# A change to a kernel

A Trainium2 kernel in raw Bass for eight cores. Each change is traced through the code before it is run; then its result is given, and at the end why.

## The inputs

From the reference program:

~~~python
D_MODEL = 1024
BATCH = 8
SEQ = 8192
DEPTH = 1
DEC_BATCH = 16
DEC_SEQ = 32
PAST_LEN = 2048
CHUNK = 64
SGU_CHUNK = 128
N_SGU_HEADS = 4
SGU_WIDTH = D_MODEL // 2
SGU_HEAD_DIM = SGU_WIDTH // N_SGU_HEADS
N_CONV_GROUPS = 4
CONV_WIDTH = D_MODEL // 2
CONV_K = 3
MIX_WIDTH = SGU_WIDTH + CONV_WIDTH
IN_PROJ = 2 * SGU_WIDTH + 3 * CONV_WIDTH
N_MEM = 256
N_MEM_HEADS = 4
MEM_HEAD_DIM = D_MODEL // N_MEM_HEADS
D_FF = -(-8 * D_MODEL // (3 * 256)) * 256
ALPHA = (2.0 * DEPTH) ** 0.25
BETA = (8.0 * DEPTH) ** -0.25
LN_EPS = 1e-5
kernel_name = 'hybrid_sgu_shortconv_memxattn_step'
def setup_inputs(seed: int = 0) -> dict:
    key = jax.random.key(seed)
    ks = iter(jax.random.split(key, 40))
    nrm = lambda shape, scale: jax.random.normal(next(ks), shape, jnp.float32) * scale
    gain = lambda shape: 1.0 + nrm(shape, 0.01)
    L = DEPTH
    return {
        'x_prompt': nrm((BATCH, SEQ, D_MODEL), 1.0),
        'x_sample': nrm((DEC_BATCH, DEC_SEQ, D_MODEL), 1.0),
        'cache_mem_k': nrm((L, DEC_BATCH, N_MEM, N_MEM_HEADS, MEM_HEAD_DIM), 1.0),
        'cache_mem_v': nrm((L, DEC_BATCH, N_MEM, N_MEM_HEADS, MEM_HEAD_DIM), BETA),
        'state_conv': nrm((L, DEC_BATCH, CONV_K - 1, CONV_WIDTH), 1.0),
        'mem_prompt': nrm((BATCH, N_MEM, D_MODEL), 1.0),
        'w_in': nrm((L, D_MODEL, IN_PROJ), D_MODEL ** -0.5),
        'sgu_ln_g': gain((L, N_SGU_HEADS, SGU_HEAD_DIM)),
        'sgu_ln_b': nrm((L, N_SGU_HEADS, SGU_HEAD_DIM), 0.01),
        'w_s': nrm((L, N_SGU_HEADS, SGU_CHUNK, SGU_CHUNK), SGU_CHUNK ** -0.5),
        'b_s': gain((L, N_SGU_HEADS, SGU_CHUNK)),
        'w_conv': nrm((L, CONV_K, CONV_WIDTH), CONV_K ** -0.5),
        'w_out': nrm((L, MIX_WIDTH, D_MODEL), BETA * MIX_WIDTH ** -0.5),
        'ln_mix_g': gain((L, D_MODEL)),
        'ln_mix_b': nrm((L, D_MODEL), 0.01),
        'w_q': nrm((L, D_MODEL, D_MODEL), D_MODEL ** -0.5),
        'w_mem_k': nrm((L, D_MODEL, D_MODEL), D_MODEL ** -0.5),
        'w_mem_v': nrm((L, D_MODEL, D_MODEL), BETA * D_MODEL ** -0.5),
        'w_mem_o': nrm((L, D_MODEL, D_MODEL), BETA * D_MODEL ** -0.5),
        'ln_mem_g': gain((L, D_MODEL)),
        'ln_mem_b': nrm((L, D_MODEL), 0.01),
        'w_gate': nrm((L, D_MODEL, D_FF), D_MODEL ** -0.5),
        'w_up': nrm((L, D_MODEL, D_FF), D_MODEL ** -0.5),
        'w_down': nrm((L, D_FF, D_MODEL), BETA * D_FF ** -0.5),
        'ln_ffn_g': gain((L, D_MODEL)),
        'ln_ffn_b': nrm((L, D_MODEL), 0.01),
    }
~~~

## The kernel

This version passes the check below. Parts that the changes do not touch are left out, as marked.

~~~python
import contextlib
import heapq
import numpy as np
import concourse.bass as bass
import concourse.mybir as mybir
from concourse.bass_utils import run_bass_kernel_spmd
F32 = mybir.dt.float32
BF16 = mybir.dt.bfloat16
FP16 = mybir.dt.float16
AF = mybir.ActivationFunctionType
ALU = mybir.AluOpType
D = 1024
DFF = 2816
NF = DFF // 128
# ... lines 15 to 17 left out
TT = 512
# ... lines 19 to 49 left out
    def bitcast(self, *a, **k):
        return View(self.lease, self.steps + (("bitcast", a, k),))
# ... lines 52 to 83 left out
        self.dma = stream is not None
# ... lines 85 to 88 left out
        self.nbytes = nbytes
# ... lines 90 to 95 left out
        self.table = table
        self.leases = []
class Sched:
# ... lines 99 to 107 left out
    def op(self, eng, fn, reads=(), writes=(), dma=None, dur=0.1, nbytes=0, pkt=8, table=None, dprio=0.0):
        o = Op(eng, fn, dma, dur, self.prio + dprio, nbytes, pkt, len(self.ops), table)
        reads, writes = flat(reads), flat(writes)
        deps = []
        for b in reads:
            deps.extend(b.writers)
            if b.excl:
                deps.extend(r for r in b.readers if r.eng != eng)
        for b in writes:
            deps.extend(b.writers)
            deps.extend(b.readers)
        seen = set()
        for d in deps:
            if d is o or id(d) in seen:
                continue
            seen.add(id(d))
            o.deps.append(d)
        for b in reads:
            b.readers.append(o)
        for b in writes:
            if b.readers:
                b.writers = [o]
                b.readers = []
            else:
                b.writers.append(o)
        for b in {id(b): b for b in list(reads) + list(writes)}.values():
            if b.lease is not None:
                b.lease.ops.append(o)
                o.leases.append(b.lease)
        self.ops.append(o)
        return o
# ... lines 139 to 162 left out
    def order(self):
# ... lines 164 to 168 left out
        dma = {"t": 0.0, "v": 0}
        table = None
# ... lines 171 to 237 left out
        while ev:
            t, _, kind, x = heapq.heappop(ev)
            if kind == 2:
# ... lines 241 to 243 left out
            if kind == 0:
                e = x.eng
                heapq.heappush(ready[e], (x.prio, x.seq, x))
            else:
                e = x
                if kind == 1:
# ... lines 250 to 259 left out
            elif e == "tensor":
                skip, o = [], None
                while ready[e]:
                    c = heapq.heappop(ready[e])
                    got = choose(c[2], t)
                    if got is not None:
                        o = c[2]
                        break
# ... lines 268 to 274 left out
            if e == "scalar" and o.table is not None and table is not None and o.table != table:
                same = [c for c in ready[e] if c[2].table in (None, table) and c[0] < o.prio + 0.25]
                if same:
                    c = min(same)
                    ready[e].remove(c)
                    heapq.heapify(ready[e])
# ... lines 281 to 287 stand in the diff
                occ = o.dur
                if e == "scalar" and o.table is not None:
                    if table is not None and o.table != table:
                        occ += 1.4
                    table = o.table
                o.fin = t + occ
# ... lines 294 to 298 left out
            push(t + occ, 1, e)
# ... lines 300 to 305 left out
    def emit(self, final_wait_eng="sync"):
# ... lines 307 to 319 left out
        for e in QUEUES:
            for o in q[e]:
                best = {}
                dmadeps = {}
                for d in o.deps:
                    if d.dma:
                        if d.cnt > dmadeps.get(d.stream, 0):
# ... lines 327 to 342 left out
        with contextlib.ExitStack() as st:
# ... lines 344 to 346 left out
            for e in QUEUES:
# ... lines 348 to 350 left out
                def body(eng, ops=ops, e=e):
# ... lines 352 to 354 left out
                    for o in ops:
                        for pe_, d in o.best.items():
                            if waited.get(pe_, 0) < d.sig:
                                eng.wait_ge(sems[pe_], d.sig)
                                waited[pe_] = d.sig
                        for s, c in o.dmadeps.items():
                            if dwaited.get(s, 0) < c:
# ... lines 362 to 368 left out
                    if e == final_wait_eng:
                        for s, c in total.items():
                            if dwaited.get(s, 0) < c:
                                eng.wait_ge(dsems[s], c)
                getattr(block, e)(body)
A_PIECES = ["in_v"] + ["in_c%d" % m for m in range(4)] + ["out0", "out1"]
B_PIECES = ["gu%d" % j for j in range(NF // 2)] + ["d%d_%d" % (h, k) for h in range(2) for k in range(3)]
# ... lines 376 to 382 stand in the diff
def piece_cols(name):
    return 3072 if name in ("d0_2", "d1_2") else 4096
def build(NT, debug=False):
    nc = bass.Bass("TRN2", target_bir_lowering=False)
    SEQ = NT * TT
    def din(name, shape, dt=F32):
        return nc.dram_tensor(name, shape, dt, kind="ExternalInput").ap()
    def dout(name, shape, dt=F32):
        return nc.dram_tensor(name, shape, dt, kind="ExternalOutput").ap()
# ... lines 392 to 400 left out
    small = din("small", [128, 36])
# ... lines 402 to 408 left out
    mk_o = dout("mem_k_prompt", [256, D])
    mv_o = dout("mem_v_prompt", [256, D])
    cvp_o = dout("conv_prompt", [128, 8])
# ... lines 412 to 420 stand in the diff
        banks = [st.enter_context(nc.psum_tensor("bank%d" % i, [128, 512], F32)) for i in range(8)]
        S = Sched(nc, banks, {"A": range(8), "B": range(8)})
        op = S.op
        B = {}
        def buf(name, excl=False):
            if name not in B:
                B[name] = Buf(name, excl)
            return B[name]
        NRA, NU = 3, 16
        ra = [T("ra%d" % i, [128, 4096], BF16) for i in range(NRA)]
        rb = T("rb", [128, NU * 1024], BF16)
# ... lines 432 to 434 left out
        F2 = T("F2", [128, 8, TT], FP16)
        hT = T("hT", [128, NF, TT], BF16)
        NXB = 3
        xb = [T("xb%d" % i, [128, D], BF16) for i in range(NXB)]
        vh = T("vh", [128, 4, 512], BF16)
# ... lines 440 to 442 left out
        NSG = 4
        sg = [T("sg%d" % i, [128, TT], F32) for i in range(NSG)]
# ... lines 445 to 451 left out
        ident16 = T("ident16", [128, 128], FP16)
        WT = T("WT", [128, 4, 128], BF16)
        WTS = T("WTS", [64, 4, 64], BF16)
        smallT = T("smallT", [128, 36], F32)
        halo_p = T("halo_p", [128, 4, 2], F32)
        mhalf = T("mhalf", [128, 4], F32)
        NST = 11
# ... lines 459 to 461 left out
        rs = [T("rs%d" % i, [128, 4], F32) for i in range(NST)]
        nm = [T("nm%d" % i, [128, 4], F32) for i in range(NST)]
# ... lines 464 to 467 left out
        FS0, FS1 = [early[:, 2560 + i * 512:3072 + i * 512].rearrange("p (k n) -> p k n", k=8) for i in range(2)]
        FS2 = early[:, 2048:2560].bitcast(FP16).rearrange("p (k n) -> p k n", k=8)
        hS = early[:, 3584:4992].rearrange("p (f n) -> p f n", f=NF)
# ... lines 471 to 476 stand in the diff
            return View(le), Buf("bank", True, le)
        def c_mm(n, cols):
            return n * max(0.056, (cols + 6) / 2400.0)
# ... lines 480 to 483 left out
        def V(fn, reads, writes, cols, **k):
            return op("vector", fn, reads, writes, dur=c_v(cols), **k)
        def A(fn, reads, writes, cols, **k):
            return op("scalar", fn, reads, writes, dur=c_a(cols), **k)
        def P(fn, reads, writes, dur, **k):
            return op("gpsimd", fn, reads, writes, dur=dur, **k)
        def MM(items, reads, writes, cols):
            items = list(items)
# ... lines 492 to 497 left out
        def rot(name, n):
            i = ctr.get(name, 0)
            ctr[name] = i + 1
            return i % n
        rctr = {"A": 0, "B": 0}
# ... lines 503 to 513 stand in the diff
            if r == "B":
                us = units(4, 4)
                return us[0], rb[:, us[0] * 1024:us[0] * 1024 + 4096], tuple(buf("ringB%d" % u) for u in us)
            while (r, rctr[r] % NRA) in pinned:
                rctr[r] += 1
            i = rctr[r] % NRA
            rctr[r] += 1
            return i, ra[i], buf("ringA%d" % i)
        def store(name, src, b, stream, nco=4096):
            dst = wsc[sidx[name]]
# ... lines 524 to 540 stand in the diff
                   dma="r%s%d" % (r, i), nbytes=256 * nco, dprio=dprio)
            else:
                src = wp[widx[name]]
                to = dst[:].bitcast(FP16) if gu else dst
                op("gpsimd", lambda e: e.dma_start(out=to[:, 0:nco], in_=src[:, 0:nco]), [], [b],
                   dma="f%s%d" % (r, i), nbytes=512 * nco, pkt=16, dprio=dprio)
                if t == 0:
                    buf("ld_" + name).writers = [S.ops[-1]]
# ... lines 549 to 564 stand in the diff
        P(lambda e: e.memset(ident[:], 0.0), [], [buf("ident")], 0.3)
        P(lambda e: e.affine_select(out=ident[:], in_=ident[:], compare_op=ALU.not_equal, fill=1.0, base=0,
                                    pattern=[[-1, 128]], channel_multiplier=1), [buf("ident")], [buf("ident")], 0.5)
        P(lambda e: e.tensor_copy(out=ident16[:], in_=ident[:]), [buf("ident")], [buf("ident16")], 0.3)
        P(lambda e: e.memset(halo_p[:], 0.0), [], [buf("halo_p")], 0.3)
        P(lambda e: e.memset(WTS[:], 0.0), [], [buf("WTS")], 0.3)
        op("sync", lambda e: e.dma_start(out=smallT[:], in_=small), [], [buf("small")], dma="c0", nbytes=1 << 14)
        op("sync", lambda e: e.dma_start(out=tmp[0][:], in_=wsT.rearrange("j h i -> j (h i)")), [], [buf("tmp0")], dma="c1", nbytes=1 << 18)
        op("sync", lambda e: e.dma_start(out=sg[0][:], in_=bsr.to_broadcast([128, 512])), [], [buf("sg0")], dma="c2", nbytes=1 << 18)
        for z in range(2):
            op("gpsimd", lambda e, z=z: e.dma_start(out=WTS[z * 32:(z + 1) * 32, :, z * 32:(z + 1) * 32], in_=wsT_s),
               [], [buf("WTS")], dma="c3", nbytes=1 << 15)
        def load_xt(t):
            op("gpsimd", lambda e: e.dma_start(out=F0[:], in_=xpT[:, t]), [], [buf("F0_%d" % s) for s in range(4)],
               dma="xt", nbytes=1 << 21, pkt=16, dprio=-0.7)
        def load_x_rows(c, s):
            op("gpsimd", lambda e: e.dma_start(out=c.x[s], in_=xp[c.t * TT + s * 128:c.t * TT + (s + 1) * 128, :]),
               [], c.bx[s][:1], dma="xr%d_%d" % (c.t, s), nbytes=1 << 19, pkt=4)
        def flip_x(c, s):
            j = rot("xb", NXB)
            V(lambda e: e.tensor_copy(out=xb[j][:], in_=c.x[s]), c.bx[s][:1], [buf("xb%d" % j)], 1024)
            flip(xb[j][:], buf("xb%d" % j), 128, 8, c.F0[:, :, s * 128:(s + 1) * 128], buf(c.pre + "F0_%d" % s), c.pl)
        def load_x(t, after=()):
            i = t % 2
            op("sync", lambda e: e.dma_start(out=xbuf[i][:], in_=xp[t * TT:(t + 1) * TT, :].rearrange("(s p) d -> p s d", p=128)),
               after, [buf("x%d_%d" % (i, s)) for s in range(4)], dma="x%d" % i, nbytes=1 << 21, pkt=4, dprio=-0.1)
        def load_ln(i, after):
            op("sync", lambda e: e.dma_start(out=lng[i][:], in_=ln_g[i].to_broadcast([128, D])), after, [buf("lng%d" % i)],
               dma="cg%d" % i, nbytes=1 << 19, pkt=4)
            op("sync", lambda e: e.dma_start(out=lnb[i][:], in_=ln_b[i].to_broadcast([128, D])), after, [buf("lnb%d" % i)],
               dma="cb%d" % i, nbytes=1 << 19, pkt=4)
        V(lambda e: e.memset(tmp[0][64:128, :].rearrange("p (h i) -> p h i", h=4)[:, :, 0:64], 0.0), [buf("tmp0")], [buf("tmp0")], 256)
        V(lambda e: e.tensor_copy(out=WT[:], in_=tmp[0][:].rearrange("p (h i) -> p h i", h=4)), [buf("tmp0")], [buf("WT")], 512)
        V(lambda e: e.memset(sg[1][:, 0:128], 1.0), [], [buf("sg1")], 128)
        bk, bb = bank("A")
        MM([(bk[:], sg[1][:, 0:128], tmp[0][:], True, True)], [buf("sg1"), buf("tmp0")], [bb], 2048)
        for h in range(4):
            V(lambda e, h=h, bk=bk: e.scalar_tensor_tensor(
                out=biasT[:, h, :], in0=bk[:, h * 128:(h + 1) * 128], scalar=smallT[:, 4 + h:5 + h],
                in1=sg[0][:, h * 128:(h + 1) * 128], op0=ALU.mult, op1=ALU.add), [bb, buf("small"), buf("sg0")], [buf("biasT")], 128)
        bk, bb = bank("A")
        MM([(bk[:], sg[1][0:32, 0:128], tmp[0][0:32, :], True, True)], [buf("sg1"), buf("tmp0")], [bb], 2048)
        for h in range(4):
            V(lambda e, h=h, bk=bk: e.scalar_tensor_tensor(
                out=biasS[:, h, :], in0=bk[:, h * 128:h * 128 + 32], scalar=smallT[:, 4 + h:5 + h],
                in1=sg[0][:, h * 128:h * 128 + 32], op0=ALU.mult, op1=ALU.add), [bb, buf("small"), buf("sg0")], [buf("biasS")], 32)
        def rsqrt_stats(i, SP, n):
            V(lambda e: e.tensor_scalar(out=ve[i][0:SP, 0:n], in0=mv[i][0:SP, 0:n, 1], scalar1=EPS, scalar2=None, op0=ALU.add),
              [buf("mv%d" % i)], [buf("ve%d" % i)], 4)
            P(lambda e: e.tensor_tensor(out=rs[i][0:SP, 0:n], in0=ve[i][0:SP, 0:n], in1=mhalf[0:SP, 0:n], op=ALU.pow),
              [buf("ve%d" % i), buf("mhalf")], [buf("rs%d" % i)], 1.5)
        def sgu_v(bk, bb, SP, emit_out):
            i = 8 + rot("st", 2)
            for h in range(4):
                V(lambda e, h=h: e.bn_stats(out=stat[i][0:SP, h, :], in_=bk[0:SP, h * 128:(h + 1) * 128]),
                  [bb], [buf("stat%d" % i)], 128)
            for h in range(4):
                V(lambda e, h=h: e.bn_aggr(out=mv[i][0:SP, h, :], in_=stat[i][0:SP, h, :]),
# ... lines 623 to 628 left out
        def resid(bk, bb, xv, bx, half, SP, i):
            sl = slice(half * 512, (half + 1) * 512)
# ... lines 631 to 633 left out
        def ln_apply(xv, bx, SP, li, i):
# ... lines 635 to 637 left out
            V(lambda e: e.scalar_tensor_tensor(out=xv, in0=xv, scalar=mv[i][0:SP, 0, 0:1], in1=lng[li][0:SP, :],
                                               op0=ALU.subtract, op1=ALU.mult), bx + [buf("mv%d" % i), buf("lng%d" % li)], bx, 1024)
            V(lambda e: e.scalar_tensor_tensor(out=xv, in0=xv, scalar=rs[i][0:SP, 0:1], in1=lnb[li][0:SP, :],
                                               op0=ALU.mult, op1=ALU.add), bx + [buf("rs%d" % i), buf("lnb%d" % li)], bx, 1024)
        def flip(src, b_src, SP, n, dst, b_dst, pl, own=(), ty=BF16):
# ... lines 643 to 645 left out
            unit, b_unit = (ident, "ident") if ty is BF16 else (ident16, "ident16")
            def fn(e):
                for c in range(n):
                    i_ = e.transpose(pv[:, c * W:(c + 1) * W], src[:, c * 128:(c + 1) * 128], unit[0:SP, 0:SP])
                return i_
            op("tensor", fn, [b_src, buf(b_unit)], [bb], dur=0.07 * n)
            A(lambda e: e.activation(out=dst, in_=pv[:, 0:n * W].rearrange("p (c i) -> p c i", c=n), func=AF.Copy), [bb], [b_dst] + list(own), n * W)
        def to_feature(xv, bx, SP, dst, b_dst, on_pe, pl="A", ty=BF16, own=()):
            j = rot("xb", NXB)
            row = xb[j][0:SP, :].bitcast(ty)
            A(lambda e: e.activation(out=row, in_=xv, func=AF.Copy), bx, [buf("xb%d" % j)], 1024)
            if on_pe:
                flip(row, buf("xb%d" % j), SP, 8, dst, b_dst, pl, own, ty)
            else:
                op("scalar", lambda e: e.dma_start_transpose(out=dst, in_=row), [buf("xb%d" % j)], [b_dst],
                   dma="tr%d" % j, nbytes=1 << 19, pkt=4)
        class Tile:
            pass
        def prompt_tile(t):
# ... lines 665 to 667 left out
            c.pre, c.F0, c.F1, c.vh, c.hold, c.pl = "", F0, F1, vh, False, "A"
# ... lines 669 to 673 left out
        def in_proj_v(c, rg, brg, parts=None):
            parts = parts or [(0, 8, brg)]
            if c.sample:
# ... lines 677 to 680 left out
                def out(i, h):
                    A(lambda e: e.activation(out=tmp[1][0:64, h * 128:(h + 1) * 128], in_=bk[0:64, h * 128:(h + 1) * 128],
                                             func=AF.Identity, scale=rs[i][0:64, h:h + 1], bias=nm[i][0:64, h:h + 1]),
                      [bb, buf("rs%d" % i), buf("nm%d" % i)], [buf("tmp1")], 128)
                sgu_v(bk, bb, 64, out)
                A(lambda e: e.activation(out=vS[:], in_=tmp[1][0:64, :], func=AF.Copy), [buf("tmp1")], [buf("vS")], 512)
                V(lambda e: e.tensor_tensor(out=tmp[1][0:64, :], in0=tmp[1][0:64, :], in1=xin[0][0:64, :], op=ALU.mult),
                  [buf("tmp1"), buf("xin0")], [buf("tmp1")], 512)
                V(lambda e: e.tensor_tensor(out=tmp[1][0:64, :], in0=tmp[1][0:64, :], in1=xin[1][0:64, :], op=ALU.add),
                  [buf("tmp1"), buf("xin1")], [buf("tmp1")], 512)
                op("sync", lambda e: e.dma_start(out=sv_o, in_=tmp[1][0:64, :]), [buf("tmp1")], [], dma="o_sv", nbytes=1 << 17)
                return
            for s in range(4):
                bk, bb = bank(c.pl)
                for k0, k1, bp in parts:
                    MM([(bk[:], c.F0[:, k, s * 128:(s + 1) * 128], rg[:, k * 512:(k + 1) * 512], k == 0, k == 7) for k in range(k0, k1)],
                       [buf(c.pre + "F0_%d" % s), brg, bp], [bb], 512)
# ... lines 698 to 704 stand in the diff
            if c.sample:
                FT, bF, n, nseg, L = FS0, [buf("FS0")], 64, 2, 32
                bk, bb = bank(c.pl)
                MM([(bk[:, g * 64:(g + 1) * 64], rg[:, k * 512 + g * 128:k * 512 + (g + 1) * 128], FT[:, k, :], k == 0, k == 7)
                    for g in range(4) for k in range(8)], bF + [brg], [bb], 64)
                pxin, pgc, pgb, pu = [(bk[:, g * 64:(g + 1) * 64], bb) for g in range(4)]
                dst, b_dst = FS1, [buf("FS1_%d" % (4 + m)), buf("FS1_%d" % m)]
                gain, bias = None, biasS[:, m, None, :]
            else:
                FT, bF, n, nseg, L = c.F0, [buf(c.pre + "F0_%d" % s) for s in range(4)], TT, 1, TT
                dst, b_dst = c.F1, [buf(c.pre + "F1_%d" % (4 + m)), buf(c.pre + "F1_%d" % m)]
# ... lines 716 to 721 left out
            j = rot("cx", 2)
            xs_ = xin[j][:, 0:n]
            cx3 = cx[j][:, 0:nseg * (L + 2)].rearrange("p (g l) -> p g l", g=nseg)
            ac = xs_
            ac3 = ac.rearrange("p (g l) -> p g l", g=nseg)
            bxi, bcx = buf("xin%d" % j), buf("cx%d" % j)
            bac = bxi
            A(lambda e: e.activation(out=xs_, in_=pxin[0], func=AF.Copy), [pxin[1]], [bxi], n)
            if c.sample:
                A(lambda e: e.activation(out=cx3[:, :, 0:2], in_=smallT[:, 20 + 4 * m:24 + 4 * m].rearrange("p (b r) -> p b r", b=2), func=AF.Copy),
                  [buf("small")], [bcx], 4)
            else:
                A(lambda e: e.activation(out=cx3[:, 0, 0:2], in_=halo_p[:, m, :], func=AF.Copy), [buf("halo_p%d" % m), buf("halo_p")], [bcx], 2)
                pgc = proj(1)
            V(lambda e: e.tensor_tensor(out=cx3[:, :, 2:2 + L], in0=pgc[0].rearrange("p (g l) -> p g l", g=nseg),
                                        in1=xs_.rearrange("p (g l) -> p g l", g=nseg), op=ALU.mult), [pgc[1], bxi], [bcx], n)
            if c.sample:
                A(lambda e: e.activation(out=hal_s[:, 4 * m:4 * m + 4].rearrange("p (b r) -> p b r", b=2), in_=cx3[:, :, L:L + 2], func=AF.Copy),
# ... lines 740 to 746 stand in the diff
            if not c.sample:
                pgb = proj(2)
            V(lambda e: e.tensor_tensor(out=dst[:, 4 + m, :], in0=pgb[0], in1=ac, op=ALU.mult), [pgb[1], bac], [b_dst[0]], n)
            bk, bb = bank(c.pl)
            if c.sample:
                MM([(bk[:, 0:64], vS[:, m * 128:(m + 1) * 128], WTS[:, m, :], True, True)], [buf("vS"), buf("WTS")], [bb], 64)
                t_ = tmp[0][:, 0:64]
                V(lambda e: e.scalar_tensor_tensor(out=t_.rearrange("p (g l) -> p g l", g=2), in0=bk[:, 0:64].rearrange("p (g l) -> p g l", g=2),
                                                   scalar=smallT[:, m:m + 1], in1=bias.to_broadcast([128, 2, 32]), op0=ALU.mult, op1=ALU.add),
                  [bb, buf("small"), buf("biasS")], [buf("tmp0")], 64)
                V(lambda e: e.tensor_tensor(out=dst[:, m, :], in0=t_, in1=pu[0], op=ALU.mult), [buf("tmp0"), pu[1]], [b_dst[1]], 64)
                return
            MM([(bk[:, s * 128:(s + 1) * 128], c.vh[:, s, m * 128:(m + 1) * 128], WT[:, m, :], True, True) for s in range(4)],
               [buf(c.pre + "vh%d" % s) for s in range(4)] + [buf("WT")], [bb], 128)
            k = rot("tmp", 2)
            V(lambda e: e.scalar_tensor_tensor(out=tmp[k][:].rearrange("p (s i) -> p s i", s=4), in0=bk[:].rearrange("p (s i) -> p s i", s=4),
                                               scalar=smallT[:, m:m + 1], in1=biasT[:, m, None, :].to_broadcast([128, 4, 128]),
                                               op0=ALU.mult, op1=ALU.add), [bb, buf("small"), buf("biasT")], [buf("tmp%d" % k)], 512)
            pu = proj(3)
            V(lambda e: e.tensor_tensor(out=dst[:, m, :], in0=tmp[k][:], in1=pu[0], op=ALU.mult), [buf("tmp%d" % k), pu[1]], [b_dst[1]], 512)
        def out_half(c, half, rg, brg, li):
            if c.sample:
# ... lines 769 to 771 left out
                src, b_src = ((FS1, [buf("FS1_%d" % k) for k in range(8)]), (FSq, [buf("FSq0"), buf("FSq1")]))[li]
                MM([(bk[0:64, :], src[:, k, :], rg[:, k * 512:(k + 1) * 512], k == 0, k == 7) for k in range(8)], b_src + [brg], [bb], 512)
                resid(bk, bb, xS[:], [buf("xS0"), buf("xS1")], half, 64, c.st)
                if half == 1:
                    ln_apply(xS[:], [buf("xS0"), buf("xS1")], 64, li, c.st)
                    d_, b_ = ((FS0, "FS0"), (FS2, "FS2"))[li]
                    to_feature(xS[:], [buf("xS0"), buf("xS1")], 64, d_[:], buf(b_), True, "B", FP16 if li else BF16, [buf("vS")] if li else [])
                return
            for s in range(4):
                bk, bb = bank("A")
                MM([(bk[:], c.F1[:, k, s * 128:(s + 1) * 128], rg[:, k * 512:(k + 1) * 512], k == 0, k == 7) for k in range(8)],
                   [buf(c.pre + "F1_%d" % k) for k in range(8)] + [brg], [bb], 512)
# ... lines 784 to 790 left out
        def to_tile(c, s, li):
            d_, b_ = ((F0, "F0_%d"), (F2, "F2_%d"))[li]
            to_feature(c.x[s], c.bx[s][:1], 128, d_[:, :, s * 128:(s + 1) * 128], buf(b_ % s), c.t < T_DMA, "B" if li else "A", FP16 if li else BF16)
        def scores(c, hp, rg, brg):
            for h in (2 * hp, 2 * hp + 1):
                for ch in (2 * h, 2 * h + 1):
# ... lines 797 to 800 left out
                    A(lambda e, bk=bk, ch=ch: e.activation(out=F1[:, ch, :], in_=bk[:], func=AF.Exp, scale=1.0 / 16.0),
                      [bb], [buf("F1_%d" % ch)], 512, table="exp")
                norm_p(F1, "F1_", h, TT)
        def norm_p(FT, bn, h, n):
            bk, bb = bank("A")
            MM([(bk[:, 0:n], ones_bf[:], FT[:, 2 * h + mc, :], mc == 0, mc == 1) for mc in range(2)],
               [buf("ones"), buf(bn + str(2 * h)), buf(bn + str(2 * h + 1))], [bb], n)
            A(lambda e: e.activation(out=rden[:, 0:n], in_=bk[:, 0:n], func=AF.Ln), [bb], [buf("rden")], n, table="exp")
            A(lambda e: e.activation(out=rden[:, 0:n], in_=rden[:, 0:n], func=AF.Exp, scale=-1.0), [buf("rden")], [buf("rden")], n, table="exp")
            for mc in range(2):
# ... lines 811 to 817 stand in the diff
                bk, bb = bank("A")
                MM([(bk[:, g * 64:(g + 1) * 64], rg[:, plain(g // 2, g % 2, k)], FS2[:, k, :], k == 0, k == 7)
                    for g in range(4) for k in range(8)], [buf("FS2"), brg], [bb], 64)
                i = rot("sg", NSG)
                A(lambda e: e.activation(out=sg[i][:, 0:128], in_=bk[:, 0:128], func=AF.Silu), [bb], [buf("sg%d" % i)], 128, table="silu")
                V(lambda e: e.tensor_tensor(out=hS[:, 2 * j:2 * j + 2, :], in0=bk[:, 128:256].rearrange("p (f n) -> p f n", f=2),
                                            in1=sg[i][:, 0:128].rearrange("p (f n) -> p f n", f=2), op=ALU.mult),
                  [bb, buf("sg%d" % i)], [buf("hS")], 128)
                return
            for f2 in range(2):
                bks = []
                for g in range(2):
                    bk, bb = bank("B")
# ... lines 831 to 834 left out
                i = rot("sg", NSG)
                f = 2 * j + f2
                A(lambda e, bg=bg, i=i: e.activation(out=sg[i][:], in_=bg[:], func=AF.Silu), [bbg], [buf("sg%d" % i)], 512, table="silu")
                V(lambda e, bu=bu, i=i, f=f: e.tensor_tensor(out=hT[:, f, :], in0=bu[:], in1=sg[i][:], op=ALU.mult),
                  [bbu, buf("sg%d" % i)], [buf("hT%d" % f)], 512)
        def weight_sums(j, rg, brg):
            i, raw, b = slot("B")
            w = [rg[:, i_ * 1024:(i_ + 1) * 1024] for i_ in range(4)]
            a11, a12, a22, a21 = w
            dst = raw[:].bitcast(FP16)
# ... lines 845 to 851 stand in the diff
        def row_sums(first):
            t1, t3, t4 = TB
            own = [buf(n) for n in EARLY] if first else []
            b11, b12, b21, b22 = F2[:, 0:4, H1], F2[:, 0:4, H2], F2[:, 4:8, H1], F2[:, 4:8, H2]
            for o_, x_, y_, r_, w_ in ((t1, b12, b11, F2b, [buf("T1")] + own), (t3, b22, b12, F2b[2:], [buf("T3")] + own),
                                       (b12, b22, t1, F2b[2:] + [buf("T1")], F2b[2:]), (t4, b21, b12, F2b, [buf("T4")] + own)):
                V(lambda e, o_=o_, x_=x_, y_=y_: e.tensor_tensor(out=o_, in0=x_, in1=y_, op=ALU.subtract), r_, w_, 512)
        def gate_up_7(c, j, w):
            t1, t3, t4 = TB
            b11, t2, b21, b22 = F2[:, 0:4, H1], F2[:, 0:4, H2], F2[:, 4:8, H1], F2[:, 4:8, H2]
            (a11, ba11), (a12, ba12), (a22, ba22) = [w["gu", i] for i in range(3)]
            (s1, bs1), (s2, bs2), (s3, bs3), (s4, bs4) = [w["gs", i] for i in range(4)]
            (ba, bba), (bb, bbb) = bank("B"), bank("B")
            def prod(bk, w, x, reads, writes, first):
                items = [(bk[:, f * 256:(f + 1) * 256], w[:, k * 256 + f * 128:k * 256 + (f + 1) * 128], x[:, k, :], first and f == 0 and k == 0)
                         for f in range(2) for k in range(4)]
                def fn(e):
                    for o_, l_, r_, s_ in items:
# ... lines 870 to 894 stand in the diff
                if kp == 0:
                    if half == 0:
                        c.st = 10
                    c.dbk = bank("A")
                bk, bb = c.dbk
                MM([(bk[0:64, :], hS[:, k, :], rg[:, (k - k0) * 512:(k - k0 + 1) * 512], k == 0, k == NF - 1) for k in range(k0, k1)],
                   [buf("hS"), brg], [bb], 512)
                if kp == 2:
                    bx = [buf("xS0"), buf("xS1")]
                    resid(bk, bb, xS[:], bx, half, 64, c.st)
                    if half == 1:
                        ln_apply(xS[:], bx, 64, 2, c.st)
                        op("sync", lambda e: e.dma_start(out=ys, in_=xS[:]), bx, [], dma="o_s", nbytes=1 << 18)
                return
            if kp == 0:
                c.dbk = [bank("B") for _ in range(4)]
            for s in range(4):
                bk, bb = c.dbk[s]
                MM([(bk[:], hT[:, k, s * 128:(s + 1) * 128], rg[:, (k - k0) * 512:(k - k0 + 1) * 512], k == 0, k == NF - 1) for k in range(k0, k1)],
                   [buf("hT%d" % k) for k in range(k0, k1)] + [brg], [bb], 512)
                if kp == 2:
                    bx = c.bx[s]
                    resid(bk, bb, c.x[s], bx, half, 128, 4 + s)
                    if half == 1:
                        ln_apply(c.x[s], bx[:1], 128, 2, 4 + s)
                        op("sync", lambda e, s=s: e.dma_start(out=c.y[s], in_=c.x[s]), bx[:1], [], dma="y%d_%d" % (c.t % 2, s), nbytes=1 << 19, pkt=4)
        fv = F2.rearrange("p f n -> p (f n)").bitcast(BF16)
        hv = hT.rearrange("p f n -> p (f n)")
# ... lines 923 to 926 left out
        VT = vh.rearrange("p s n -> p (s n)").rearrange("p (k m) -> p k m", k=8)
# ... lines 928 to 931 left out
        def fill(name):
            r = "B" if name == "n1" else "A"
            i, dst, b = slot(r)
            pinned.update((r, i + n) for n in range(4 if r == "B" else 1))
            mslot[name] = (dst, b, i)
            return dst, b
        def evac(dst, src, bb, b_dst, cols, i):
            if i % 2 or i == 4:
                A(lambda e: e.activation(out=dst, in_=src, func=AF.Copy), [bb], [b_dst], cols)
            else:
                V(lambda e: e.tensor_copy(out=dst, in_=src), [bb], [b_dst], cols)
        def mem_proj(pn, half, dsto, dT, b_dT, own=()):
            rg, brg = piece("B", "%s%d" % (pn, half), 0, 0.0)
            for mc in range(2):
                bk, bb = bank("B")
                MM([(bk[:], memT[:, k, mc * 128:(mc + 1) * 128], rg[:, k * 512:(k + 1) * 512], k == 0, k == 7) for k in range(8)],
                   [buf("memT"), brg], [bb], 512)
                j = rot("sg", NSG)
                V(lambda e, bk=bk, j=j: e.tensor_copy(out=sg[j][:], in_=bk[:]), [bb], [buf("sg%d" % j)], 512)
                op("scalar", lambda e, j=j, mc=mc: e.dma_start(
                    out=dsto[mc * 128:(mc + 1) * 128, half * 512:(half + 1) * 512], in_=sg[j][:]), [buf("sg%d" % j)], [],
# ... lines 953 to 956 left out
        def fold_m(hp):
            rg, brg = piece("B", "qT%d" % hp, 0, 0.0)
            dst, b_dst = fill("m%d" % hp)
# ... lines 960 to 966 left out
        def fold_n(half, rg, brg):
            dst, b_dst = fill("n%d" % half)
# ... lines 969 to 999 left out
        def run_A(tiles, t):
            def at(f):
# ... lines 1002 to 1032 left out
        def first_A(cS, c, c1):
            def at(f):
# ... lines 1035 to 1082 left out
            for half in range(2):
                at(0.28 + 0.05 * half)
                mem_proj("mk", half, mk_o, KT, buf("KT%d" % half))
            for half in range(2):
                at(0.38 + 0.05 * half)
                fold_m(half)
            for half in range(2):
                at(0.53 + 0.05 * half)
                mem_proj("mv", half, mv_o, VT, buf("VT%d" % half), [buf("vh%d" % s) for s in range(4)])
            for hp in range(2):
                at(0.6 + 0.1 * hp)
                scores(c, hp, *mslot["m%d" % hp][0:2])
            at(0.71)
            for s in range(4):
                to_tile(c1, s, 0)
            at(0.61)
            for i in range(2):
                op("gpsimd", lambda e, i=i: e.dma_start(out=KS[i], in_=kT[1 + i]), [], [buf("KS%d" % i)] + [buf("qF0_%d" % s) for s in range(4)],
                   dma="k%d" % (1 + i), nbytes=1 << 20)
            for half in range(2):
                at(0.63 + 0.05 * half)
                sample_q(half)
                sample_scores(half)
            at(0.69)
            for i in range(2):
                op("gpsimd", lambda e, i=i: e.dma_start(out=VS[i], in_=vS_in[i]), [], [buf("VS%d" % i)] + [buf("qF1_%d" % k) for k in range(8)],
                   dma="k%d" % (3 + i), nbytes=1 << 20)
            sample_pv()
            for half in range(2):
                at(0.73 + 0.06 * half)
                rg, brg = piece("B", "mo%d" % half, 0, 0.0)
# ... lines 1114 to 1125 left out
        def run_B(tiles, t):
            n = NF // 2
            for j in range(n):
                S.prio = t + 1.0 + 0.6 * j / n
                if j == 7:
                    pinned.clear()
                name = "gu%d" % j
                if t > T_SUMS:
                    w = cell_units(j)
                else:
                    rg, brg = piece("B", name, t)
                    if t < T_SUMS:
                        for c in tiles:
                            gate_up(c, j, rg, brg)
                        continue
# ... lines 1141 to 1147 stand in the diff
                for kp in range(3):
                    S.prio = t + 1.6 + 0.2 * half + 0.06 * kp
                    rg, brg = piece("B", "d%d_%d" % (half, kp), t)
                    for c in tiles:
# ... lines 1152 to 1154 left out
        cS.pl = "B"
        cS.t = -1
        for t in range(NT):
            tiles = [prompt_tile(t)]
            if t == 0:
                S.prio = -1.0
                op("gpsimd", lambda e: e.dma_start(out=FS0[:], in_=xsT), [], [buf("FS0")], dma="xst", nbytes=1 << 17, pkt=1, dprio=-0.55)
                op("sync", lambda e: e.dma_start(out=xin[0][0:64, :], in_=sgg_i.to_broadcast([64, 512])), [], [buf("xin0")], dma="c4", nbytes=1 << 17)
                op("sync", lambda e: e.dma_start(out=xin[1][0:64, :], in_=sgb_i.to_broadcast([64, 512])), [], [buf("xin1")], dma="c5", nbytes=1 << 17)
                c1 = prompt_tile(1)
                c1.pre, c1.F0, c1.F1, c1.vh, c1.hold, c1.pl = "q", F0e, F1e, vhe, True, "B"
# ... lines 1166 to 1192 left out
def make_in_maps(inputs, NT):
    f = lambda a: np.ascontiguousarray(np.asarray(a, dtype=np.float32))
    w_in = f(inputs["w_in"][0])
    def kpn(w):
        k, n = w.shape
        return w.reshape(k // 128, 128, n).transpose(1, 0, 2).reshape(128, -1)
    pieces = np.zeros((len(W_PIECES), 128, 4096), np.float32)
    def put(name, w):
        a = kpn(w)
# ... lines 1202 to 1206 left out
    for h in range(2):
        sl = slice(h * 512, (h + 1) * 512)
        put("out%d" % h, f(inputs["w_out"][0])[:, sl])
        put("mk%d" % h, f(inputs["w_mem_k"][0])[:, sl])
        put("mv%d" % h, f(inputs["w_mem_v"][0])[:, sl])
        put("mo%d" % h, f(inputs["w_mem_o"][0])[:, sl])
        put("qT%d" % h, wqT[sl, :])
        put("q%d" % h, f(inputs["w_q"][0])[:, sl])
        for k in range(3):
            put("d%d_%d" % (h, k), f(inputs["w_down"][0])[k * 1024:(k + 1) * 1024, sl])
# ... lines 1217 to 1223 stand in the diff
    w_s = f(inputs["w_s"][0])
    shared = {
        "w_pieces": pieces,
        "w_s_t": np.ascontiguousarray(w_s.transpose(2, 0, 1)),
# ... lines 1228 to 1237 left out
    for c in range(NCORES):
# ... lines 1239 to 1250 left out
        m["small"] = np.ascontiguousarray(np.concatenate([small0, sc.reshape(2, 2, 4, 128).transpose(3, 2, 0, 1).reshape(128, 16)], axis=1))
        in_maps.append(m)
    return in_maps
def run(inputs, NT):
    nc = _get_nc(NT)
    in_maps = make_in_maps(inputs, NT)
    res = run_bass_kernel_spmd(nc, in_maps, core_ids=list(range(NCORES)))
# ... lines 1258 to 1269 left out
~~~

## The check

Each version is built for the chip and then run in the instruction-level simulator with its race detector on. The run must end, and the outputs must be finite and agree with the reference within bounds. A version can fail by a data race, a semaphore race, a deadlock, NaN or inf, wrong values, a read of memory that it has not written, or a refusal by the build. The simulator fills memory that was never written with NaN and refuses most reads of bytes that still belong to an earlier tile.

## Change 1, to the kernel above

~~~diff
--- before.py
+++ after.py
@@ -281,7 +281,7 @@
                     heapq.heappush(ready[e], (o.prio, o.seq, o))
                     o = c[2]
             if o.dma:
-                occ = 1.0 if e == "gpsimd" else 0.08
+                occ = {"gpsimd": 1.0, "scalar": 1.25}.get(e, 0.08)
                 rings[e].append([o.nbytes, t + occ + 0.6, o])
                 dma_step(t)
             else:
@@ -376,7 +376,6 @@
 PRE_PIECES = ["mk0", "mk1", "mv0", "mv1", "qT0", "qT1", "q0", "q1", "mo0", "mo1"]
 W_PIECES = A_PIECES + PRE_PIECES + B_PIECES
 KV_PIECES = ["m0", "m1", "n0", "n1"]
-SUM_PIECES = ["gs%d" % j for j in range(NF // 2)]
 STORE_AT = {"in_v": 2, "in_c0": 2, "in_c1": 2, "in_c2": 2, "in_c3": 2, "out0": 2, "out1": 2}
 STORE_AT.update({"gu%d" % j: j % 2 for j in range(NF // 2)})
 STORE_AT.update({"d%d_%d" % (h, k): 1 for h in range(2) for k in range(3)})
@@ -412,9 +411,10 @@
     cvs_o = dout("conv_sample", [128, 16])
     sv_o = dout("sgu_v_sample", [64, 512])
     widx = {n: i for i, n in enumerate(W_PIECES)}
-    SP_PIECES = A_PIECES + B_PIECES + KV_PIECES + SUM_PIECES
+    SP_PIECES = A_PIECES + B_PIECES + KV_PIECES
     sidx = {n: i for i, n in enumerate(SP_PIECES)}
     wsc = nc.dram_tensor("wsc", [len(SP_PIECES), 128, 4096], BF16, kind="Internal").ap()
+    wcell = nc.dram_tensor("wcell", [NF // 2, 128, 7168], BF16, kind="Internal").ap()
     with contextlib.ExitStack() as st:
         def T(name, shape, dt):
             return st.enter_context(nc.sbuf_tensor(name, shape, dt))
@@ -471,6 +471,7 @@
         EARLY = ["xS0", "xS1", "vS", "FS0", "FS2", "hS", "kst0", "kst1"] + ["FS1_%d" % k for k in range(8)]
         TB = [early[:, i * 1024:(i + 1) * 1024].bitcast(FP16).rearrange("p (k n) -> p k n", k=4) for i in range(3)]
         s5 = [early_t[:, 1536 + i * 512:2048 + i * 512] for i in range(2)]
+        side = [(sg[0][:], "sg0", sg[1][:], "sg1"), (sg[2][:], "sg2", sg[3][:], "sg3"), (s5[0], "s5_0", s5[1], "s5_1")]
         guard_t = T("guard", [1, 1], F32)
         def bank(p):
             le = Lease(p)
@@ -503,11 +504,15 @@
         stored = set()
         pinned = set()
         def units(n, step):
-            u = -(-rctr["B"] // step) * step % NU
-            while u + n > NU and step > 1 or any(("B", (u + i) % NU) in pinned for i in range(n)):
-                u = (u + step) % NU
+            u = -(-rctr["B"] // step) * step
+            while True:
+                if u + n > NU:
+                    u = 0
+                if not any(("B", u + i) in pinned for i in range(n)):
+                    break
+                u += step
             rctr["B"] = u + n
-            return [(u + i) % NU for i in range(n)]
+            return list(range(u, u + n))
         def unit(u):
             return rb[:, u * 1024:(u + 1) * 1024], buf("ringB%d" % u)
         def slot(r):
@@ -524,17 +529,17 @@
             op("sync", lambda e: e.dma_start(out=dst[:, 0:nco], in_=src[:, 0:nco]), [b], [buf("wsc_" + name)],
                dma=stream, nbytes=256 * nco, dprio=0.05)
             stored.add(name)
-        def load_unit(name, n, u, dprio=-0.35):
-            src, (dst, b) = wsc[sidx[name]], unit(u)
-            op("sync", lambda e: e.dma_start(out=dst, in_=src[:, n * 1024:(n + 1) * 1024]), [buf("wsc_" + name)], [b],
-               dma="rB%d" % u, nbytes=1 << 18, dprio=dprio)
+        def load_units(name, n, u, w, dprio):
+            src = wsc[sidx[name]]
+            op("sync", lambda e: e.dma_start(out=rb[:, u * 1024:(u + w) * 1024], in_=src[:, n * 1024:(n + w) * 1024]), [buf("wsc_" + name)],
+               [buf("ringB%d" % (u + i)) for i in range(w)], dma="rB%d" % u, nbytes=w << 18, dprio=dprio)
         def piece(r, name, t, dprio=-0.35):
             i, dst, b = slot(r)
             nco = piece_cols(name)
             gu = name[:2] == "gu"
             if name in stored and r == "B":
-                for n in range(nco // 1024):
-                    load_unit(name, n, i + n, dprio)
+                for n in range(0, nco // 1024, 2):
+                    load_units(name, n, i + n, min(2, nco // 1024 - n), dprio)
             elif name in stored:
                 src = wsc[sidx[name]]
                 op("sync", lambda e: e.dma_start(out=dst[:, 0:nco], in_=src[:, 0:nco]), [buf("wsc_" + name)], [b],
@@ -549,16 +554,31 @@
                 if name in sidx and t >= STORE_AT.get(name, 0):
                     store(name, dst, b, "w%s%d" % (r, i), nco)
             return (dst[:].bitcast(FP16) if gu else dst), b
-        CELL = (("gs", 0), ("gu", 0), ("gu", 1), ("gs", 1), ("gs", 2), ("gs", 3), ("gu", 2))
+        CELL = ((("gs", 0), ("gu", 0)), (("gu", 1), ("gs", 1)), (("gs", 2), ("gs", 3), ("gu", 2)))
         def cell_units(j):
-            out = {}
-            for (kind, n), u in zip(CELL, units(7, 1)):
-                load_unit("%s%d" % (kind, j), n, u)
-                v, b = unit(u)
-                out[kind, n] = (v.bitcast(FP16), b)
+            out, at = {}, 0
+            for group in CELL:
+                n = len(group)
+                us = units(n, 1)
+                dst, src = rb[:, us[0] * 1024:(us[0] + n) * 1024], wcell[j][:, at * 1024:(at + n) * 1024]
+                op("sync", lambda e, dst=dst, src=src: e.dma_start(out=dst, in_=src), [buf("cell%d" % j)], [buf("ringB%d" % u) for u in us],
+                   dma="rB%d" % us[0], nbytes=n << 18, dprio=-0.35)
+                for name, u in zip(group, us):
+                    v, b = unit(u)
+                    out[name] = (v.bitcast(FP16), b)
+                at += n
             return out
-        def cell_parts(rg, brg, sm, bsm):
-            return {(kind, n): ((rg, sm)[kind == "gs"][:, n * 1024:(n + 1) * 1024], (brg, bsm)[kind == "gs"][n]) for kind, n in CELL}
+        def cell_parts(j, rg, brg, sm, bsm):
+            out, at = {}, 0
+            for group in CELL:
+                for kind, n in group:
+                    src, b = (rg, brg) if kind == "gu" else (sm, bsm)
+                    out[kind, n] = (src[:, n * 1024:(n + 1) * 1024], b[n])
+            for kind, n, w, at in (("gu", 0, 2, 1), ("gu", 2, 1, 6), ("gs", 0, 1, 0), ("gs", 1, 1, 3), ("gs", 2, 2, 4)):
+                src, b = (rg, brg) if kind == "gu" else (sm, bsm)
+                op("sync", lambda e, src=src, n=n, w=w, at=at: e.dma_start(out=wcell[j][:, at * 1024:(at + w) * 1024], in_=src[:, n * 1024:(n + w) * 1024].bitcast(BF16)),
+                   [b[n + i] for i in range(w)], [buf("cell%d" % j)], dma="wc%s%d" % (kind, n), nbytes=w << 18, dprio=0.05)
+            return out
         S.prio = -2.0
         P(lambda e: e.memset(ones_bf[:], 1.0), [], [buf("ones")], 0.3)
         P(lambda e: e.memset(mhalf[:], -0.5), [], [buf("mhalf")], 0.3)
@@ -698,7 +718,7 @@
                 def out(i, h, bk=bk, bb=bb, s=s):
                     A(lambda e: e.activation(out=c.vh[:, s, h * 128:(h + 1) * 128], in_=bk[:, h * 128:(h + 1) * 128],
                                              func=AF.Identity, scale=rs[i][:, h:h + 1], bias=nm[i][:, h:h + 1]),
-                      [bb, buf("rs%d" % i), buf("nm%d" % i)], [buf(c.pre + "vh%d" % s)], 128)
+                      [bb, buf("rs%d" % i), buf("nm%d" % i)], [buf(c.pre + "vh%d" % s)], 310)
                 sgu_v(bk, bb, 128, out)
         def in_proj_c(c, m, rg, brg):
             w0 = 8 + 3 * m
@@ -740,7 +760,7 @@
                   [bcx], [buf("hal_s")], 4)
             else:
                 A(lambda e: e.activation(out=halo_p[:, m, :], in_=cx3[:, 0, L:L + 2], func=AF.Copy), [bcx], [buf("halo_p%d" % m)], 2)
-            A(lambda e: e.activation(out=ac3, in_=cx3[:, :, 0:L], func=AF.Copy, scale=smallT[:, w0:w0 + 1]), [bcx, buf("small")], [bac], n)
+            A(lambda e: e.activation(out=ac3, in_=cx3[:, :, 0:L], func=AF.Copy, scale=smallT[:, w0:w0 + 1]), [bcx, buf("small")], [bac], n + 100)
             for k in (1, 2):
                 V(lambda e, k=k: e.scalar_tensor_tensor(out=ac3, in0=cx3[:, :, k:k + L], scalar=smallT[:, w0 + k:w0 + k + 1], in1=ac3,
                                                         op0=ALU.mult, op1=ALU.add), [bcx, bac, buf("small")], [bac], n)
@@ -811,7 +831,7 @@
                 V(lambda e, mc=mc: e.tensor_tensor(out=FT[:, 2 * h + mc, :], in0=FT[:, 2 * h + mc, :], in1=rden[:, 0:n], op=ALU.mult),
                   [buf("rden"), buf(bn + str(2 * h + mc))], [buf(bn + str(2 * h + mc))], n)
         def plain(g, f2, k):
-            b_ = ((0, 1), (3, 2))[g][k // 4]
+            b_ = ((3, 2), (0, 1))[g][k // 4]
             return slice(b_ * 1024 + (k % 4) * 256 + f2 * 128, b_ * 1024 + (k % 4) * 256 + (f2 + 1) * 128)
         def gate_up(c, j, rg, brg):
             if c.sample:
@@ -845,7 +865,6 @@
             s1, s2, s3, s4 = [dst[:, i_ * 1024:(i_ + 1) * 1024] for i_ in range(4)]
             for o_, x_, y_, f_ in ((s1, a21, a22, ALU.add), (s3, a11, a21, ALU.subtract), (s2, s1, a11, ALU.subtract), (s4, a12, s2, ALU.subtract)):
                 V(lambda e, o_=o_, x_=x_, y_=y_, f_=f_: e.tensor_tensor(out=o_, in0=x_, in1=y_, op=f_), [brg] + ([b] if f_ is ALU.subtract else []), [b], 512)
-            store("gs%d" % j, raw, b, "wB%d" % i)
             return dst, b
         H1, H2 = slice(0, 256), slice(256, 512)
         F2b = [buf("F2_%d" % s) for s in range(4)]
@@ -870,25 +889,26 @@
                         i_ = e.matmul(o_, lhsT=l_, rhs=r_, start=s_, stop=True, skip_group_check=True)
                     return i_
                 op("tensor", fn, reads, writes, dur=c_mm(8, 256))
-            i5, ia, ib = rot("s5", 2), rot("sg", NSG), rot("sg", NSG)
-            b5, bsa, bsb = buf("s5_%d" % i5), buf("sg%d" % ia), buf("sg%d" % ib)
+            i5 = rot("side", 3)
+            (p5, b5), (up, bup) = (side[i5][0], buf(side[i5][1])), (side[i5][2], buf(side[i5][3]))
             pair = lambda x: x.rearrange("p (f n) -> p f n", f=2)
             bh = [buf("hT%d" % f) for f in (2 * j, 2 * j + 1)]
             prod(bb, s1, t1, [bs1, buf("T1")], [bbb, bba], True)
-            A(lambda e: e.activation(out=s5[i5], in_=bb[:], func=AF.Copy), [bbb], [b5], 512)
+            A(lambda e: e.activation(out=p5, in_=bb[:], func=AF.Copy), [bbb], [b5], 512)
             prod(ba, a11, b11, [ba11] + F2b[:2], [bba], True)
             A(lambda e: e.activation(out=bb[:], in_=ba[:], func=AF.Copy), [bba], [bbb], 512)
             prod(ba, a12, b21, [ba12] + F2b[:2], [bba], False)
             prod(bb, s2, t2, [bs2] + F2b[2:], [bbb], False)
-            A(lambda e: e.activation(out=sg[ia][:], in_=ba[:], func=AF.Silu), [bba], [bsa], 512, table="silu")
-            V(lambda e: e.tensor_tensor(out=ba[:], in0=bb[:], in1=s5[i5], op=ALU.add), [bbb, b5], [bba], 512)
+            A(lambda e: e.activation(out=up, in_=ba[:], func=AF.Copy), [bba], [bup], 512)
+            V(lambda e: e.tensor_tensor(out=ba[:], in0=bb[:], in1=p5, op=ALU.add), [bbb, b5], [bba], 512)
             prod(bb, s3, t3, [bs3, buf("T3")], [bbb], False)
             prod(ba, s4, b22, [bs4] + F2b[2:], [bba], False)
-            V(lambda e: e.tensor_tensor(out=s5[i5], in0=bb[:], in1=s5[i5], op=ALU.add), [bbb, b5], [b5], 512)
-            A(lambda e: e.activation(out=sg[ib][:], in_=ba[:], func=AF.Silu), [bba], [bsb], 512, table="silu")
+            V(lambda e: e.tensor_tensor(out=p5, in0=bb[:], in1=p5, op=ALU.add), [bbb, b5], [b5], 512)
+            A(lambda e: e.activation(out=p5, in_=p5, func=AF.Silu), [b5], [b5], 512, table="silu")
             prod(bb, a22, t4, [ba22, buf("T4")], [bbb], False)
-            V(lambda e: e.tensor_tensor(out=hT[:, 2 * j:2 * j + 2, H1], in0=pair(bb[:]), in1=pair(sg[ia][:]), op=ALU.mult), [bbb, bsa], bh, 512)
-            V(lambda e: e.tensor_tensor(out=hT[:, 2 * j:2 * j + 2, H2], in0=pair(s5[i5]), in1=pair(sg[ib][:]), op=ALU.mult), [b5, bsb], bh, 512)
+            A(lambda e: e.activation(out=bb[:], in_=bb[:], func=AF.Silu), [bbb], [bbb], 512, table="silu")
+            V(lambda e: e.tensor_tensor(out=hT[:, 2 * j:2 * j + 2, H2], in0=pair(ba[:]), in1=pair(p5), op=ALU.mult), [bba, b5], bh, 512)
+            V(lambda e: e.tensor_tensor(out=hT[:, 2 * j:2 * j + 2, H1], in0=pair(bb[:]), in1=pair(up), op=ALU.mult), [bbb, bup], bh, 512)
         def down(c, half, kp, rg, brg):
             k0, k1 = kp * 8, min(NF, kp * 8 + 8)
             if c.sample:
@@ -1141,7 +1161,7 @@
                 if j == 0:
                     row_sums(t == T_SUMS)
                 if t == T_SUMS:
-                    w = cell_parts(rg, brg, *weight_sums(j, rg, brg))
+                    w = cell_parts(j, rg, brg, *weight_sums(j, rg, brg))
                 for c in tiles:
                     gate_up_7(c, j, w)
             for half in range(2):
@@ -1217,7 +1237,7 @@
     wg, wu = f(inputs["w_gate"][0]), f(inputs["w_up"][0])
     for j in range(NF // 2):
         sl = slice(j * 256, (j + 1) * 256)
-        blocks = [kpn(w) for w in (wg[0:512, sl], wg[512:1024, sl], wu[512:1024, sl], wu[0:512, sl])]
+        blocks = [kpn(w) for w in (wu[0:512, sl], wu[512:1024, sl], wg[512:1024, sl], wg[0:512, sl])]
         pieces[W_PIECES.index("gu%d" % j)] = np.concatenate(blocks, axis=1)
     def featT(x, n):
         return f(x).reshape(n, 8, 128).transpose(2, 1, 0)
~~~

### Trace

1. The hunks in order.
- Order model: a scalar-queue DMA occupies 1.25 instead of 0.08.
- `SUM_PIECES` is dropped; `wsc` loses 11 entries, and `wcell` [11,128,7168] BF16 is added in DRAM.
- `side`: three pairs over sg0..sg3 and s5_0, s5_1.
- `units`: no wrap inside one group.
- `load_unit` becomes `load_units`: one DMA over up to w units, stream `rB%d` of the first unit.
- `cell_units`: three loads of 2, 2 and 3 units from `wcell`.
- `cell_parts`: five stores into `wcell[j]`, streams `wcgu0`, `wcgu2`, `wcgs0`, `wcgs1`, `wcgs2`.
- Two duration arguments change (310, n + 100).
- `plain`, `blocks`: gate and up swap places. `weight_sums` no longer stores. `gate_up_7`: new evacuation and Silu. Caller: `cell_parts(j, ...)`.

2. Durations and order. Waits are still made from `o.deps`, whatever the order. Nothing breaks here by itself.

3. `units`. With step 4, n 4: rctr 0, 4, 8, 12 gives u = 0, 4, 8, 12; rctr 16 gives u + n = 20 > 16, so u = 0. With step 1, n 3 at rctr 14: 17 > 16, so u = 0; at 13 it fits, 13..15. Can the loop run for ever? Only if every candidate is pinned. The one pinned B range is the four units of `n1`, so a free range exists.

4. Load streams. Can two loads on `rB0` be in flight together? Both write ringB0, and `op` gives the later one `deps.extend(b.writers)` and `deps.extend(b.readers)`. The later load waits for the earlier one's count before issue, whatever the widths. A three-unit load from 2 and a later load from 3 use different streams and are ordered by ringB3. These close.

5. `wcell` offsets. CELL order gives gs0 at 0, gu0 1, gu1 2, gs1 3, gs2 4, gs3 5, gu2 6. The stores put gu0..1 at 1..2, gu2 at 6, gs0 at 0, gs1 at 3, gs2..3 at 4..5. Seven units are written, 7168 columns, and the loads read [0,2048), [2048,4096), [4096,7168). The sum pieces and gu views are FP16, bitcast to BF16 for the store: two bytes each. `buf("cell%d" % j)` keeps all five as writers, since no reader comes between, so a load depends on all five. Every byte read has been written.

6. Gate/up swap. `blocks` is now wu top, wu bottom, wg bottom, wg top. So a11, a12 are up and a21, a22 gate. `plain` for g = 0 picks 3 for k < 4 and 2 after: wg top, wg bottom; g = 1 picks 0, 1. In `gate_up_7`, ba after a11·b11 + a12·b21 is up on H1, copied to `up`. Next ba = bb + p5 plus s4·b22 is up on H2; p5 = bb + p5 is gate on H2; bb after a22·t4 is gate on H1. The products are `ba * silu(p5)` into H2 and `silu(bb) * up` into H1. The values agree.

7. Operands. The in-place Silu reads and writes fp32 PSUM on ScalarE, which the Trainium skill's PSUM page permits (4-byte writes). Each VectorE product has one PSUM input. Is s5_1 safe as `up`? It is written after prod(s1, t1), which reads T1, whose first write takes the EARLY buffers as `own`; that closes the overlay. sg0..sg3 go through the same buf names as before.

8. The new store streams. The question is whether two DMAs of one stream can be in flight. The old stores used `w%s%d` with the slot number: a slot's next store follows a rewrite of that slot, which waits for the earlier store as a reader. The new names carry kind and n but no j and no slot.

9. Run T_SUMS with the ring aligned at 0. j = 0: gu0 in units 0..3, sums in 4..7. j = 1: gu1 in 8..11, sums in 12..15. j = 2: gu2 in 0..3, sums in 4..7. For j = 0, the last store, `wcgs2`, reads units 6, 7 and writes cell0. For j = 1, `wcgs2` reads units 14, 15 and writes cell1. They share no buffer, so `op` makes no edge between them; the printed `op` has no rule for streams.

10. Does another wait on the sync queue close it? Inside one j the five stores are chained through cell j, so issuing wcgu2 waits for wcgu0, and so on to wcgs2, which nothing follows in that chain. The j = 1 chain waits on its own j = 1 counts and on VectorE's sums in 12..15. The gu2 load writes 0..3, which wcgs2 never reads. No gu load of this run gives the sync queue a wait on j = 0's wcgs2.

11. Who waits on j = 0's count? VectorE, before the j = 2 sums overwrite units 6, 7, needs `wcgs2 >= 16`. By then j = 1's wcgs2 may be issued: it needs only the j = 1 sums, earlier on VectorE, and its own chain. Both then post to one semaphore. The Trainium skill's DMA page says a DMA adds its 16 as up to sixteen independent +1 writes, completion is not FIFO per issuing engine, and two in flight on one semaphore let a wait pass before the first has landed. So, where the order places j = 0's wcgs2 behind j = 1's wcgs1, `>= 16` can be met by a mix of j = 0 and j = 1 increments while units 6, 7 are still being read.

12. The front of the chain has the same question. wcgu0 of j = 1 needs only gu1 loaded, so the order may place it before wcgu2 of j = 0, whose wait would then be met by two increments. This depends on the computed order, as step 11 does.

13. Lines 327 to 342 and 362 to 368, where waits and increments are emitted, are partly left out. The printed wait loops run over `o.best` and `o.dmadeps`, both from `o.deps`, and show no wait for an earlier DMA of the same stream.

14. Weighing: ring, offsets, algebra and overlay hold. The stores share five semaphores across eleven j, and for wcgs2 no printed edge orders one trip's increment against the wait for the trip before. The forecast is a semaphore race, met before the overwrite behind it shows as a data race; the remaining doubt is a hidden per-stream wait.

Verdict before the run: it fails with a semaphore race (chance of passing: 22 in 100).

### Result

The version failed with a semaphore race.

~~~text
SemaphoreRace: SP (I-35460) waits for semaphore $178 d_wcgu0 >= 80, which can be met by SP (I-35452) (incremented it to 80) and also by SP (I-35458) (incremented it to 96): on hardware the wait may pass after either.
~~~

## Trying a fix

Step 12 found it. On `wcgu0`, 80 is j = 4's count (I-35452) and 96 is j = 5's (I-35458), issued before SP's wait I-35460. Each store must follow its stream's predecessor; a buffer per stream supplies that for all five, without more semaphores.

~~~diff
--- before.py
+++ after.py
@@ -578,5 +578,5 @@
                 src, b = (rg, brg) if kind == "gu" else (sm, bsm)
                 op("sync", lambda e, src=src, n=n, w=w, at=at: e.dma_start(out=wcell[j][:, at * 1024:(at + w) * 1024], in_=src[:, n * 1024:(n + w) * 1024].bitcast(BF16)),
-                   [b[n + i] for i in range(w)], [buf("cell%d" % j)], dma="wc%s%d" % (kind, n), nbytes=w << 18, dprio=0.05)
+                   [b[n + i] for i in range(w)], [buf("cell%d" % j), buf("wc%s%d" % (kind, n))], dma="wc%s%d" % (kind, n), nbytes=w << 18, dprio=0.05)
             return out
         S.prio = -2.0
~~~

Through `deps.extend(b.writers)`, j = 5's store on `wcgu0` waits for 80 before it is issued, so its increment follows those that any wait for 80 counts; the same holds for VectorE's waits on `wcgs2`. The new edges run from later to earlier operations, so they form no cycle. The changed order may expose a second fault in the wider loads or in the side buffers, but their printed dependencies close. Chance of passing: 85 in 100.

The patched version passed the check.

The run confirms that, with consecutive stores of a stream ordered by a buffer, the check passes; the patched version was not run on a chip. It cures the fault and keeps the wider loads and the five streams. It gives up overlap between trips on one stream: SP holds the next store until the last has landed. "Each store must follow" is stricter than the rule: on a reused stream the next store may instead be ordered after every wait for the earlier count, and separate semaphores could also serve. That 80 and 96 belong to j = 4 and j = 5 assumes that the stream's stores are counted in the order of the trips; the lines that assign the counts are left out. No hunk was tested alone.

## Why change 1 failed

The deciding rule comes from the printed `op`: it builds edges from buffers alone, so a shared stream name orders nothing. For a wait for at least a count on equal increments, such as these of 16, an increment that the wait did not count is safe only when it is ordered after that wait or after the increments that the wait counted.

On a chip (not run) the wait may pass on a mix of the two stores' increments, and because `dwaited` skips repeated waits, a later SP load into the stored units need not wait for 80 again. It could overwrite bytes still being read only where its packets run on another DMA engine than the store's: within one ring a later write comes after an earlier read, and nothing is ordered across engines.

The trace in hindsight. The forecast was right. Steps 8 and 9 decided it: the names "carry kind and n but no j and no slot", and `op` "has no rule for streams". Step 12 described the reported shape. Step 11's `wcgs2` and VectorE case has the same cause but is not the reported one; the patched version orders it too. Step 13 rested on left-out lines; the doubt that step 14 kept, a hidden per-stream wait, is settled by the message: none prevented this. The pass supports the closings of steps 3 to 7 in the simulator only.

To carry over. Where several DMAs share a stream's semaphore, check for each name that the next use is ordered after the full count of the previous one or after every wait for that count, here the former by a buffer that every store on the stream writes.
